# A change to a kernel

A Trainium2 kernel in Tile. Each change is traced through the code before it is run; then its result is given, and at the end why.

## The inputs

From the reference program:

~~~python
D_MODEL = 1024
BATCH = 1
SEQ = 256
DEPTH = 2
CHUNK = 64
N_A_LAYERS = DEPTH // 2
N_B_LAYERS = DEPTH - N_A_LAYERS
A_HEADS = 8
A_KEY_DIM = 128
A_VAL_DIM = D_MODEL // A_HEADS
A_FORGET_DIM = A_HEADS * A_KEY_DIM
A_IN_DIM = 2 * A_FORGET_DIM + 2 * D_MODEL
B_HEADS = 16
B_HEAD_DIM = D_MODEL // B_HEADS
B_DIM = B_HEADS * B_HEAD_DIM
B_PAST_CHUNKS = 8
B_BAND = (B_PAST_CHUNKS + 1) * CHUNK
REL_CLIP = 256
N_REL = REL_CLIP + CHUNK
FFN_DIM = -(-8 * D_MODEL // (3 * 256)) * 256
NORM_EPS = 1e-6
N_MOD = 6
MASK_VALUE = -1e30
MIN_FORGET = 1e-30
DEPTH_2 = 1
MEM_LEN = 256
EPS = 1e-6
HEAD_DIM = 64
ATTN_WIDTH = D_MODEL // 2
ATTN_Q_HEADS = ATTN_WIDTH // HEAD_DIM
ATTN_KV_HEADS = 2
ATTN_REP = ATTN_Q_HEADS // ATTN_KV_HEADS
KV_WIDTH = ATTN_KV_HEADS * HEAD_DIM
WINDOW = 128
ATTN_BLOCK = 128
SGU_WIDTH = D_MODEL - ATTN_WIDTH
SGU_GROUP_DIM = 64
SGU_GROUPS = SGU_WIDTH // SGU_GROUP_DIM
SGU_CHUNK = 128
IN_WIDTH = ATTN_WIDTH + 2 * KV_WIDTH + 2 * SGU_WIDTH
X_HEADS = 4
def setup_inputs(seed=0):
    out = dict(first_inputs(seed))
    for name, value in second_inputs(seed + 1).items():
        if name != "x":
            out[name + "_2"] = value
    return out
def setup_inputs(seed=0):
    import zlib
    import numpy as np
    out = dict(_drawn_inputs(seed))
    spreads = {}
    factors = {'norm_mix': 2.833,
     'a_out_norm': 3.177,
     'kv_norm': 8.0,
     'q_norm_2': 2.971,
     'attn_sinks_2': 3.686,
     'sgu_norm_2': 5.084,
     'norm_cross_2': 8.0,
     'norm_mem_2': 6.437,
     'cq_norm_2': 8.0,
     'ck_norm_2': 8.0,
     'norm_ffn_2': 8.0}
    for name, (base, spread) in spreads.items():
        noise = np.random.default_rng([zlib.crc32(name.encode()), seed]).standard_normal(out[name].shape)
        drawn = base * np.exp(spread * noise) if base else spread * noise
        out[name] = __import__('jax').numpy.asarray(drawn.astype(out[name].dtype))
    for name, factor in factors.items():
        out[name] = (out[name] * factor).astype(out[name].dtype)
    return out
~~~

## The kernel

This version passes the check below. Parts that the changes do not touch are left out, as marked.

~~~python
from collections import deque
from contextlib import ExitStack
from functools import partial
from itertools import chain, islice
import numpy as np
import concourse.bass as bass
import concourse.tile as tile
from concourse import mybir
from concourse.bass import ds
from concourse.masks import make_identity
F32 = mybir.dt.float32
F32R = mybir.dt.float32r
BF16 = mybir.dt.bfloat16
I32 = mybir.dt.int32
# ... lines 15 to 17 left out
AX = mybir.AxisListType
PSUM = bass.MemoryType.PSUM
DRAM = bass.MemoryType.DRAM
P = 128
D = 1024
T = 256
KC = D // P
# ... lines 25 to 27 left out
NE = 32
# ... lines 29 to 51 left out
COLS = {}
# ... lines 53 to 66 left out
def shape_constants():
# ... lines 68 to 70 left out
    for lv in LEVELS:
# ... lines 72 to 75 left out
        masks.append(np.tile(m, (4, 1)))
# ... lines 77 to 79 left out
    before = i < j
# ... lines 81 to 93 left out
def _build(ctx, tc, nc, A, out, dbg):
    cp = ctx.enter_context(tc.tile_pool(name="const", bufs=1))
    gs = ctx.enter_context(tc.tile_pool(name="stats", bufs=1))
    wp = ctx.enter_context(tc.tile_pool(name="weights", bufs=6))
    pa = ctx.enter_context(tc.tile_pool(name="acc", bufs=1, space=PSUM))
# ... lines 99 to 102 left out
    dense = ctx.enter_context(ExitStack())
    gp = dense.enter_context(tc.tile_pool(name="dense", bufs=1))
    side = ctx.enter_context(ExitStack())
    sp = side.enter_context(tc.tile_pool(name="side", bufs=1, side="right"))
# ... lines 107 to 110 left out
    crow = sp.tile([P, D], F32, tag="mt", name="crow", bufs=2)[0:1]
    nc.sync.dma_start(crow, A["rows"][:, ROWS["c"][0]:ROWS["c"][0] + D])
# ... lines 113 to 118 left out
    ones = cp.tile([P, P], F32, name="ones")
    nc.gpsimd.memset(ones, 1.0)
# ... lines 121 to 145 left out
    tp_ = [gp]
    def uid(s):
        ctr[0] += 1
        return f"{s}{ctr[0]}"
    wcount = [0]
    slots = [wp]
# ... lines 152 to 172 left out
    def split(raw, w=512, keep=lambda i: i):
        hi = gp.tile([P, w], F32R, tag="whi", name=uid("whi"), bufs=4)
        lo = gp.tile([P, w], F32R, tag="wlo", name=uid("wlo"), bufs=4)
        keep(nc.scalar.activation(hi, raw, AF.Copy))
        keep(nc.vector.tensor_sub(lo, raw, hi.bitcast(F32)))
        return hi, lo
    def mm3(o, lh, ll, rh, rl, first, last):
        nc.tensor.matmul(o, lh, rh, start=first, stop=False, skip_group_check=True)
        nc.tensor.matmul(o, lh, rl, start=False, stop=False, skip_group_check=True)
        nc.tensor.matmul(o, ll, rh, start=False, stop=last, skip_group_check=True)
    ring = deque(range(4))
    def acc_bank(shape):
        ring.rotate(-1)
        return pa.tile(shape, F32, tag=f"acc{ring[-1]}", name=uid("acc"))
# ... lines 187 to 232 left out
    def gemm_t(w, u, n=512, pool=None, ks=range(KC)):
        ps = [bank(pool) for _ in range(n // 256)]
        for _ in steps_t(w, u, ps, n, ks):
            pass
        return ps
    def flat2(pool=None):
        return [bank(pool).rearrange("p a b -> p (a b)") for _ in range(2)]
    def gemm_n(w, u, n=512, pool=None):
        ps = flat2(pool)
        for _ in steps_n(w, u, ps, n):
            pass
        return ps
    def small(tag, w=32, dt=F32, bufs=4):
        return gs.tile([P, w], dt, tag=tag, name=uid(tag), bufs=bufs)
# ... lines 247 to 257 left out
    def squares(src, n=512):
        sq = tp_[0].tile([P, n], F32, tag="sq", name=uid("sq"), bufs=2)
        nc.scalar.activation(sq, src, AF.Square)
        return sq
    def sum_squares(src, scale=None, pool=pm, tag="mm"):
        ss = pool.tile([P, T], F32, tag=tag, name=uid("ss"))
        for kk in range(4):
            sq = tp_[0].tile([P, 2, T], F32, tag="sq", name=uid("sq"), bufs=2)
            if scale is None:
                nc.scalar.activation(sq, src(kk), AF.Square)
            else:
                for k2 in range(2):
                    nc.scalar.activation(sq[:, k2, :], src(kk)[:, k2, :], AF.Square, scale=scale(2 * kk + k2))
            for k2 in range(2):
                nc.tensor.matmul(ss, ones, sq[:, k2, :], start=kk == 0 and k2 == 0, stop=kk == 3 and k2 == 1)
        return ss
    def new_u(pool=None):
        pool = pool or gp
        return (pool.tile([P, KC, T], F32R, tag="uh", name=uid("uh")),
                pool.tile([P, KC, T], F32R, tag="ul", name=uid("ul")))
    def put_u(u, k, src, gain, r, shift=None, keep=lambda i: i):
# ... lines 279 to 281 left out
        if shift is None:
            nc.scalar.activation(hi, t, AF.Copy)
# ... lines 284 to 287 left out
    def put_hl(hi, lo, src):
        nc.scalar.activation(hi, src, AF.Copy)
        nc.vector.tensor_sub(lo, src, hi.bitcast(F32))
    def hpair(kk):
        return h[:, 2 * kk:2 * kk + 2, :]
    table("silu_and_others")
    sqs = gp.tile([P, 2, T], F32, tag="sq", name="sqs", bufs=2)
    for kk in range(4):
        sq = gp.tile([P, 2, T], F32, tag="whi", name=uid("sq"), bufs=4) if kk else sqs
        nc.scalar.activation(sq, hpair(kk), AF.Square)
        if kk:
            nc.vector.tensor_add(sqs, sqs, sq)
    cb = sp.tile([P, D], F32, name="cb")
    for i in range(2):
        ps = bank(pa).rearrange("p a b -> p (a b)")
        nc.tensor.matmul(ps, ones[0:1, :], crow[:, i * 512:i * 512 + 512], start=True, stop=True)
        nc.scalar.activation(cb[:, i * 512:i * 512 + 512], ps, AF.Silu)
    modr = gp.tile([P, 14, 8], F32, name="modr")
    modc = gp.tile([P, 14, 8], F32, name="modc")
    def mod_row(w, g, j, keep=lambda i: i):
        keep(nc.vector.scalar_tensor_tensor(w, w, 1.0, cb, op0=ALU.mult, op1=ALU.mult, accum_out=modr[:, g, j:j + 1]))
    def mod_queue(g, gain=None):
        def one(j):
            w = sp.tile([P, D], F32, tag="mt", name=uid("mt"), bufs=2)
# ... lines 312 to 315 left out
        for j in range(8):
            rows_.append((g, partial(one, j)))
    def mod_need(g):
        while any(x == g for x, _ in rows_):
            rows_.popleft()[1]()
    def mod_bias(g):
        o, _ = COLS["modb"]
# ... lines 323 to 329 left out
    def residual(kk, ps, gate=None):
        if gate is None:
            nc.vector.tensor_add(hpair(kk), ps, hpair(kk))
        else:
            for k2 in range(2):
                k = 2 * kk + k2
                nc.vector.scalar_tensor_tensor(h[:, k, :], ps[:, k2, :], gate(k), h[:, k, :], op0=ALU.mult, op1=ALU.add)
# ... lines 337 to 343 left out
    def norm(outs):
        r = inv_rms(sum_squares(hpair), D)
# ... lines 346 to 349 left out
    memv_d = dp.tile([P, 2, D], F32, name="memv_d")
    um = (sp.tile([P, KC, T], F32R, name="umh"), sp.tile([P, KC, T], F32R, name="uml"))
    def mem_prepare():
        m = []
        for i in range(2):
            m.append(sp.tile([P, 4, T], F32, tag="mt", name=uid("mt"), bufs=2))
            nc.sync.dma_start(m[i], A["memT"][i * 512:i * 512 + 512].rearrange("(k p) t -> p k t", p=P))
        r = inv_rms(sum_squares(lambda kk: m[kk // 2][:, 2 * (kk % 2):2 * (kk % 2) + 2, :], None, pb, "bg"), D)
        for k in range(KC):
            late.append(partial(put_u, um, k, m[k // 4][:, k % 4, :], col("nmem", k), r))
# ... lines 360 to 363 left out
    def mem_k(hd):
        for _ in mem_k_steps(hd):
            pass
    def mem_k_steps(hd):
# ... lines 368 to 374 left out
        nc.scalar.activation(e, ps, AF.Copy)
        sq = squares(e)
        ss = pb.tile([P, T], F32, tag="bg", name=uid("ss"))
        for c in range(2):
            nc.tensor.matmul(ss, ones, sq[:, c * T:(c + 1) * T], start=c == 0, stop=c == 1)
# ... lines 380 to 383 left out
    def mem_v(c):
        for _ in mem_v_steps(c):
            pass
    def mem_v_steps(c, pool=pb):
# ... lines 388 to 394 left out
        nc.scalar.activation(e, ps, AF.Copy)
        nc.sync.dma_start(memv_d[:, :, c * 256:c * 256 + 256], e)
    fc = gp.tile([P, 3, 8], F32, name="fc")
# ... lines 398 to 403 left out
    for k2 in range(2):
        nc.tensor.matmul(ss, ones, sqs[:, k2, :], start=k2 == 0, stop=k2 == 1)
    r = inv_rms(ss, D)
    u = new_u()
    gb = gp.tile([P, 8], F32, name="gb")
# ... lines 409 to 412 left out
    fps = [[bank(pa) for _ in range(2)] for _ in range(2)]
# ... lines 414 to 418 left out
    def u_row(k):
        wm = wslot(D)
# ... lines 421 to 432 left out
        t = gp.tile([P, T], F32, tag="ut", name=uid("ut"), bufs=2)
# ... lines 434 to 440 left out
    def w_split(n):
        raw = ws[n // 4][:, 0, (2, 3, 0, 1)[n % 4] * 512:][:, :512]
        hi = gp.tile([P, 512], F32R, tag="whi", name=uid("whi"), bufs=4)
        lo = gp.tile([P, 512], F32R, tag="wlo", name=uid("wlo"), bufs=4)
        parts.append((hi, lo))
        keep(nc.scalar.activation(hi, raw, AF.Copy))
# ... lines 447 to 449 left out
    for _ in chain(islice(row_ := u_row(0), 3), w_split(0), row_, w_split(1), w_split(2)):
# ... lines 451 to 463 left out
    with tc.tile_pool(name="hgrn", bufs=1, reuse_waits="tile") as hp:
# ... lines 465 to 479 left out
        v = hp.tile([P, 2, D], F32, name="v")
        at = hp.tile([P, 8, 3, P], F32, name="at")
# ... lines 482 to 566 left out
        def v_steps(c):
            ps = flat2(pa)
            yield from steps_n(a_in(c), u, ps, whole=whole)
            for tt in range(2):
                nc.scalar.activation(v[:, tt, (c - 4) * 512:(c - 4) * 512 + 512], ps[tt], AF.Copy)
# ... lines 572 to 601 left out
        for _ in fill:
# ... lines 603 to 607 left out
        for hf in range(2):
            ss = small("oss", 8)
            pos = []
            for tt in range(2):
                po = acc_bank([P, 4, P]) if hf else pm.tile([P, 4, P], F32, tag="mm", name=uid("po"))
                pos.append(po)
# ... lines 614 to 619 left out
                for j in range(4):
                    sq = hp.tile([P, P], F32, tag="osq", name=uid("osq"), bufs=2)
                    nc.scalar.activation(sq, po[:, j, :], AF.Square, accum_out=ss[:, 4 * tt + j:4 * tt + j + 1])
            r = inv_rms(ss, P, 8, pool=gs)
            for tt in range(2):
# ... lines 625 to 633 left out
                nc.scalar.activation(oT[0][o], tp, AF.Copy, scale=col("aon"))
# ... lines 635 to 641 left out
    def ffn(layer, shift, scale, gate, filler):
# ... lines 643 to 646 left out
        with tc.tile_pool(name=f"ffn{layer}", bufs=2, reuse_waits="tile") as fp, \
                tc.tile_pool(name=f"fw{layer}", bufs=6, reuse_waits="tile") as fw:
            slots[:] = [fw] * 6 + [wp] * 6
            wcount[0] = 0
            acc = [bank(pa) for _ in range(4)]
            def second(bk, wo, hh, hl):
                for f2, half in ((0, 0), (1, 0), (0, 1), (1, 1)) if bk == 10 else ((0, 0), (0, 1), (1, 0), (1, 1)):
                        fc = bk * 2 + f2
                        hi, lo = split(wo[(bk % 2) * 2 + f2][:, half * 512:half * 512 + 512])
                        for j in range(4):
                            sl = slice(j * P, j * P + P)
                            mm3(acc[2 * half + j // 2][:, j % 2, :], hi[:, sl], lo[:, sl], hh[:, f2, :], hl[:, f2, :],
# ... lines 659 to 661 left out
            for bk in range(11):
                w = wtile([win[:, bk * 256:bk * 256 + 256], win[:, FFN + bk * 256:FFN + bk * 256 + 256]])
                if bk % 2 == 0:
                    nf = 4 if bk < 10 else 2
                    wo = wtile(wout[bk * 256:bk * 256 + nf * P, :], nf, D)
# ... lines 667 to 679 left out
            for kk in range(4):
                residual(kk, acc[kk], mcol(gate))
# ... lines 682 to 690 left out
    with tc.tile_pool(name="band", bufs=1, reuse_waits="tile") as bp:
        u = new_u()
        u1 = new_u(bp)
        r = inv_rms(sum_squares(hpair), D)
        for k in range(KC):
            put_u(u, k, h[:, k, :], mcol(13)(k), r, mcol(12)(k))
            pause(1 if k else 6)
            late.append(partial(put_u, u1, k, h[:, k, :], mcol(7)(k), r, mcol(6)(k)))
# ... lines 699 to 704 left out
        v = bp.tile([P, 2, D], F32, name="v1")
        nc.gpsimd.memset(qz[64:128, 0::2, :], 0.0)
        nc.gpsimd.memset(qz[0:64, 1::2, :], 0.0)
        def k_out(c, i, ps):
            nc.scalar.activation(kT[:, 4 * c + 2 * i:4 * c + 2 * i + 2, :], ps[i], AF.Copy)
        def v_out(c, tt, ps):
            nc.scalar.activation(v[:, tt, c * 512:c * 512 + 512], ps[tt], AF.Copy)
        def q_out(c, i, ps):
            h0 = 8 * c + 4 * i
            for e in range(2):
                rows = slice(64 * e, 64 * e + 64)
                nc.scalar.activation(qz[rows, h0 + e:h0 + 4:2, :], ps[i][rows], AF.Copy, scale=0.125)
        for c in range(2):
            ps = gemm_n(wtile(A["kv_w"][:, D + c * 512:D + c * 512 + 512]), u, pool=pa)
# ... lines 719 to 728 left out
        def pair(j):
            mx = small("mx", 16, bufs=4)
            ss_ = []
            for e in range(2):
# ... lines 733 to 740 left out
                for tt in range(2):
# ... lines 742 to 745 left out
                    ss_.append((s, nk))
# ... lines 747 to 755 left out
            for e in range(2):
# ... lines 757 to 765 left out
                else:
                    nc.scalar.activation(pT, ptp, AF.Copy)
# ... lines 768 to 774 left out
        wo, accs, outs, held = [], [], [], []
        def start_half(half):
            wo.append(wtile(A["b_w_o"][:, half * 512:half * 512 + 512]))
            accs.append([bank(pa) for _ in range(2)])
            outs.append(steps_t(wo[half], oT, accs[half]))
            if half == 0:
                held.extend([ring.pop(), ring.pop()])
            else:
                ring.extend(held)
        for step, ops in enumerate(FS):
            for _ in range(2):
# ... lines 786 to 797 left out
        for _ in memk:
            pass
        mod_need(8)
        for half in range(2):
            if len(outs) == half:
                start_half(half)
            for _ in outs[half]:
# ... lines 805 to 812 left out
    with tc.tile_pool(name="blk2", bufs=1, reuse_waits="tile") as bp:
# ... lines 814 to 818 left out
        r = inv_rms(sum_squares(hpair, lambda k: fc[:, 1, k:k + 1]), D, eps=1)
# ... lines 820 to 839 left out
        def q_out(i, ps):
            sq = squares(ps[i])
            ss = pm.tile([P, 512], F32, tag="mm", name=uid("ss"))
            nc.tensor.matmul(ss, two, sq, start=True, stop=True)
# ... lines 844 to 848 left out
        def kv_out(ps):
            sq = squares(ps[:, 0, :], T)
            ss = pb.tile([P, T], F32, tag="bg", name=uid("ss"))
            nc.tensor.matmul(ss, two, sq, start=True, stop=True)
            vT = bp.tile([P, T], F32, name="vT2")
            nc.scalar.activation(vT, ps[:, 1, :], AF.Copy)
# ... lines 855 to 860 left out
        def x1_update():
            r1 = inv_rms(sum_squares(hpair), D, pool=bp)
# ... lines 863 to 866 left out
        def ug_steps():
# ... lines 868 to 879 left out
            nc.scalar.activation(uT[:, 2:4, :], pt, AF.Copy)
            nc.scalar.activation(g[:, :, 0:256], pn, AF.Copy)
# ... lines 882 to 890 left out
            png.append(pn)
        def pair(j):
            mx = small("mx2", 24, bufs=4)
            ss_ = []
            for e in range(2):
# ... lines 896 to 900 left out
                for tt in range(2):
# ... lines 902 to 905 left out
                    ss_.append((s, nk))
# ... lines 907 to 919 left out
            for e in range(2):
# ... lines 921 to 928 left out
                else:
                    nc.scalar.activation(pT, ptp, AF.Copy)
# ... lines 931 to 935 left out
        def gating():
            vcs = []
            for tt in range(2):
                ss1 = small("ss1", 4)
# ... lines 940 to 944 left out
                vcs.append(vc)
            yield
            ssb = pb.tile([P, T], F32, tag="bg", name=uid("ss"))
            for pp in range(2):
# ... lines 949 to 961 left out
                sq = squares(sv)
                for p2 in range(2):
                    nc.tensor.matmul(ssb, ones, sq[:, p2 * T:(p2 + 1) * T], start=pp == 0 and p2 == 0, stop=pp == 1 and p2 == 1)
# ... lines 965 to 975 left out
        nc.scalar.activation(uT[:, 0:2, :], ps[1], AF.Copy)
        png = []
        fill = ug_steps()
        def fills(n):
            for _ in range(n):
# ... lines 981 to 986 left out
        for step, n in enumerate(GN):
            if step == 2:
                poa = [bank(pa) for _ in range(2)]
# ... lines 990 to 995 left out
        for kk in range(2):
            sq = squares(poa[kk])
            for k2 in range(2):
                nc.tensor.matmul(ssa, ones, sq[:, k2 * T:(k2 + 1) * T], start=kk == 0 and k2 == 0, stop=kk == 1 and k2 == 1)
        fills(100)
        memv = mem_v_steps(3, pm)
        for _ in range(MB):
# ... lines 1003 to 1015 left out
        for half in range(2):
            ps = [bank(pa) for _ in range(2)]
            halves.append((ps, steps_t(wtile(A["w_out"][:, half * 512:half * 512 + 512]), u, ps)))
        for i in range(8):
            next(halves[i // 4][1])
            for _ in range(GI[i]):
                next(gate_steps, None)
            next(x1, None)
        for half in range(2):
            for _ in halves[half][1]:
# ... lines 1026 to 1029 left out
    if True:
# ... lines 1031 to 1034 left out
        def load_head(hd):
            if hd < 4:
                mkv.append([bp.tile([P, 2, T], F32, tag=x, name=uid(x), bufs=2) for x in ("mk", "mv")])
# ... lines 1038 to 1041 left out
        bp = cross.enter_context(tc.tile_pool(name="cross", bufs=1, reuse_waits="tile"))
# ... lines 1043 to 1046 left out
        before = kconst(mc, "before")
# ... lines 1048 to 1055 left out
        def q_out(hd, ps):
            sq = squares(ps)
            ss = pm.tile([P, T], F32, tag="mm", name=uid("ss"))
            for c in range(2):
                nc.tensor.matmul(ss, ones, sq[:, c * T:(c + 1) * T], start=c == 0, stop=c == 1)
# ... lines 1061 to 1064 left out
        def head(hd):
            mx = small("mx3", 8, bufs=4)
            ss_ = []
            for tt in range(2):
# ... lines 1069 to 1072 left out
                nc.vector.tensor_reduce(mx[:, tt:tt + 1], ps, AX.X, ALU.max, negate=True)
                nc.scalar.activation(s, ps, AF.Exp, bias=mx[:, tt:tt + 1], accum_out=mx[:, 2 + tt:3 + tt])
                ss_.append(s)
# ... lines 1076 to 1084 left out
            nc.scalar.activation(pT, ptp, AF.Copy)
# ... lines 1086 to 1104 left out
        for half in range(2):
            acc = [bank(pa) for _ in range(2)]
            co.append((acc, steps_t(wtile(A["w_co"][:, half * 512:half * 512 + 512]), oT, acc)))
# ... lines 1108 to 1122 left out
        ssn = small("ssn", 4, bufs=1)
# ... lines 1124 to 1132 left out
        def row_squares(half, tt):
            ps = rows[half, tt]
            sq = gp.tile([P, 512], F32, tag="sq", name=uid("sq"), bufs=2)
            nc.scalar.activation(sq, ps, AF.Square, accum_out=ssn[:, 2 * half + tt:2 * half + tt + 1])
        xg = {}
        def row_copy(half, tt):
            xg[half, tt] = gp.tile([P, 512], F32, tag="wlo", name=uid("xg"), bufs=4)
            nc.scalar.activation(xg[half, tt], rows[half, tt], AF.Copy)
        for _ in range(4):
# ... lines 1142 to 1149 left out
        for _ in co[1][1]:
# ... lines 1151 to 1166 left out
    if True:
        slots[:] = [ra] * NA + [rw] * (NR - 1) + [wp] * 2 + [cw] * 3 + [wp] * 4 + [(gp, "uh"), (gp, "ul"), rw, (cp, "h")]
        wcount[0] = 0
        top, two = (small(x, 16, bufs=1).rearrange("p (t e) -> p t e", t=2) for x in ("top", "tl"))
        gidx, eidx = (small(x, 16, U32, 1).rearrange("p (t e) -> p t e", t=2) for x in ("gidx", "lidx"))
# ... lines 1172 to 1175 left out
        ng = small("og", 8, bufs=1).rearrange("p (t g) -> p t g", t=2)
        nc.vector.tensor_tensor(ng, iota[:, None, 0:4].to_broadcast([P, 2, 4]), gidx[:, :, 0:1].to_broadcast([P, 2, 4]), op=ALU.not_equal)
        misc = gp.tile([P, 4, 2, NE], F32, tag="rms_r256", name="misc", bufs=2)
        sel, oh, rk, gw = (misc[:, i] for i in range(4))
# ... lines 1180 to 1185 left out
        o12 = gp.tile([P, 4, 2, NE], F32, tag="rms_r256", name="o12", bufs=2)[:, 0:2].rearrange("p a b e -> p b a e")
        nc.vector.tensor_tensor(o12, iota[:, None, None, 0:NE].to_broadcast([P, 2, 2, NE]),
                                eidx[:, :, 0:2, None].to_broadcast([P, 2, 2, NE]), op=ALU.is_equal)
        nc.vector.tensor_add(oh, o12[:, :, 0, :], o12[:, :, 1, :])
        rn = inv_rms(ssn[:, 0:2], D, 2, pool=gs, keep=keep)
        acc = [bank(pa) for _ in range(4)]
        def inject(kk):
            for k2 in range(2):
                keep(nc.tensor.matmul(acc[kk][:, k2, :], ident, h[:, 2 * kk + k2, :], start=k2 == 0, stop=False, skip_group_check=True))
        for kk in range(NI):
            inject(kk)
        rps = pm.tile([P, 3, NE], F32, tag="mm", name=uid("rk"))
        nc.tensor.matmul(rps[:, 0:2, :], before, oh, start=True, stop=False, skip_group_check=True)
        nc.tensor.matmul(rps[:, 1, :], ones, oh[:, 0, :], start=False, stop=True, skip_group_check=True)
        nc.vector.scalar_tensor_tensor(rk, rps[:, 0:2, :], 1.0, oh, op0=ALU.add, op1=ALU.mult)
        def select(es):
            gsel = gp.tile([P, 2, 2, CAP], F32, tag="rms_v256", name=uid("gsel"))
            for tt in range(2):
                nc.vector.tensor_tensor(gsel[:, tt], rk[:, tt, es, None].to_broadcast([P, 2, CAP]),
                                        iota[:, None, 1:CAP + 1].to_broadcast([P, 2, CAP]), op=ALU.is_equal)
            return gsel
        gsel = select(slice(0, 2))
        lgg = small("lgg", 8, bufs=1).rearrange("p (t e) -> p t e", t=2)
        nc.vector.tensor_copy(lgg, lg[:, :, 0:4])
        for kk in range(NI, 4):
            inject(kk)
        low.close()
        pr = ctx.enter_context(tc.tile_pool(name="ring", bufs=4, space=PSUM, reuse_waits="tile"))
        def ring(shape):
            return pr.tile(shape, F32, tag="r", name=uid("r"))
        def gather(gsel, g):
            xe = [gp.tile([P, 4, P], F32, tag="sq", name=uid("xe"), bufs=2) for _ in range(2)]
            yield [x[:, k, :] for x in xe for k in range(4)]
            for k0 in range(0, KC, g):
                ps = ring([P, g, P])
                for k in range(k0, k0 + g):
                    for tt in range(2):
                        keep(nc.tensor.matmul(ps[:, k - k0, :], xg[k // 4, tt][:, k % 4 * P:k % 4 * P + P],
                                              gsel[:, tt].rearrange("p e s -> p (e s)"), start=tt == 0, stop=tt == 1))
                for k in range(k0, k0 + g):
                    nc.scalar.activation(xe[k // 4][:, k % 4, :], ps[:, k - k0, :], AF.Copy, scale=col("nf2", k))
                yield
        def load_in(src, n=4):
            w = {}
            for nm in ("w1", "w3"):
                for kh in range(2):
                    ts = [wslot(512) for _ in range(2)]
                    for k in range(0, 4, n):
                        for e in range(2):
                            k0 = (4 * kh + k) * P
                            nc.sync.dma_start(ts[e][:, k:k + n, :], src(nm, e)[k0:k0 + n * P].rearrange("(k p) n -> p k n", p=P))
                    for e in range(2):
                        for k in range(4):
                            w[nm, e, 4 * kh + k] = ts[e][:, k, :]
            return w
        def load_out(src, cuts=(0, 512, D)):
            w = {}
            for o, o2 in zip(cuts, cuts[1:]):
                if o % 512 == 0:
                    ts = [wslot(512) for _ in range(2)]
                for e in range(2):
                    nc.sync.dma_start(ts[e][:, :, o % 512:o % 512 + o2 - o], src("w2", e)[:, o:o2].rearrange("(k p) n -> p k n", p=P))
                    for c in range(4):
                        w[e, o // 512, c] = ts[e][:, c, :]
            return w
        def hidden(w, xe, rs, feed=(), ahead=(), between=None, n=512):
            feed, ahead = iter(feed), iter(ahead)
            hps = [ring([P, 512]) for _ in range(2)]
            for i, nm in enumerate(("w1", "w3")):
                for k in range(KC):
                    for e in range(2):
                        keep(nc.tensor.matmul(hps[i][e * 64:e * 64 + 64, :], xe[k][:, e * 64:e * 64 + 64],
                                              w[nm, e, k], start=k == 0, stop=k == KC - 1))
                    for _ in range(next(ahead, 0)):
                        next(feed, None)
                    if i == 0 and k == 1 and between:
                        between()
            rs = rs()
            hs = gp.tile([P, 512], F32, tag="whi", name=uid("hs"), bufs=4)
            nc.scalar.activation(hs, hps[0], AF.Silu, scale=rs)
# ... lines 1266 to 1273 stand in the diff
                    keep(nc.tensor.transpose(tp[:, c, :], hs[:, (o + c) * P:(o + c) * P + P], ident))
                nc.scalar.activation(hT[:, o:o + n], tp, AF.Copy)
            return hT
        def outputs(w, hT, scat, cuts=(0, 512, D), last=False, done=None):
            def scatter(o, o2, ys):
                for k in range(o // P, o2 // P):
                    keep(nc.tensor.matmul(acc[k // 2][:, k % 2, :], ys[:, k * P - o:k * P - o + P], scat,
                                          start=False, stop=last, skip_group_check=True))
                if done and o2 % 256 == 0:
                    done(o2 // 256 - 1)
            after = None
            for o, o2 in zip(cuts, cuts[1:]):
                n = o2 - o
                yp = ring([P, n])
                for c in range(4):
                    for e in range(2):
                        keep(nc.tensor.matmul(yp[e * 64:e * 64 + 64, :], hT[:, c, e * 64:e * 64 + 64],
                                              w[e, o // 512, c][:, o % 512:o % 512 + n], start=c == 0, stop=c == 3))
                ys = gp.tile([P, 512], F32, tag="whi", name=uid("ys"), bufs=4)
                nc.scalar.activation(ys[:, :n], yp, AF.Copy)
                if after:
                    after()
                after = partial(scatter, o, o2, ys)
            return after
        def scatter_matrix(gsel, es):
            gwt = gp.tile([P, 2, 2, CAP], F32, tag="rms_t256", name=uid("gwt"))
            for tt in range(2):
                nc.vector.tensor_mul(gwt[:, tt], gsel[:, tt], gw[:, tt, es, None].to_broadcast([P, 2, CAP]))
            tp = ring([P, T + 1])
            for tt in range(2):
                keep(nc.tensor.matmul(tp[:, T:], gsel[:, tt].rearrange("p e s -> p (e s)"), rn[:, tt:tt + 1], start=tt == 0, stop=tt == 1))
            for tt in range(2):
                keep(nc.tensor.transpose(tp[:, tt * P:tt * P + P], gwt[:, tt].rearrange("p e s -> p (e s)"), ident))
            sc = gp.tile([P, T + 1], F32, tag="ut", name=uid("sc"), bufs=2)
            nc.vector.tensor_copy(sc, tp)
# ... lines 1309 to 1318 stand in the diff
            next(feed)
        gt = small("gt", 16, bufs=1).rearrange("p (a t) -> p a t", t=2)
        eg = small("eg", 8, bufs=1).rearrange("p (t e) -> p t e", t=2)
        nc.vector.scalar_tensor_tensor(gt[:, 0, :], top[:, :, 0], -1.0, rn, op0=ALU.mult, op1=ALU.mult)
        for tt in range(2):
            nc.scalar.activation(eg[:, tt], lgg[:, tt], AF.Exp, scale=rn[:, tt:tt + 1], bias=gt[:, 0, tt:tt + 1],
                                 accum_out=gt[:, 1, tt:tt + 1])
        nc.vector.reciprocal(gt[:, 2, :], gt[:, 1, :])
        nc.vector.tensor_sub(gt[:, 3, :], two[:, :, 1], two[:, :, 0])
        nc.vector.tensor_mul(gt[:, 3, :], gt[:, 3, :], rn)
        nc.scalar.activation(gt[:, 4, :], gt[:, 3, :], AF.Exp)
        nc.vector.tensor_scalar_add(gt[:, 5, :], gt[:, 4, :], 1.0)
        nc.vector.reciprocal(gt[:, 5, :], gt[:, 5, :])
        nc.vector.tensor_mul(gt[:, 6, :], gt[:, 5, :], gt[:, 2, :])
        nc.vector.tensor_mul(gt[:, 7, :], gt[:, 4, :], gt[:, 5, :])
        nc.vector.tensor_mul(gt[:, 7, :], gt[:, 7, :], gt[:, 2, :])
        for tt in range(2):
            nc.vector.tensor_scalar_mul(o12[:, tt, 0, :], o12[:, tt, 0, :], gt[:, 6, tt:tt + 1])
# ... lines 1337 to 1368 stand in the diff
                feed = gather(gsel, 4)
                xe = next(feed)
                next(feed)
# ... lines 1372 to 1379 stand in the diff
                with tc.For_i(0, NE, 2) as e0:
                    gsel = select(ds(e0, 2))
                    xe, *_ = gather(gsel, 4)
                    sc, rs = scatter_matrix(gsel, ds(e0, 2))
                    wcount[0] = 0
                    src = lambda nm, e: A[nm][ds(e0 + e, 1)].rearrange("o k n -> (o k) n")
                    hT = turned(hidden(load_in(src), xe, lambda: rs))
                    outputs(load_out(src), hT, sc, last=True)()
            for kk in range(4):
                write(kk)
def arrange(inputs):
    g = {k: np.asarray(v) for k, v in inputs.items()}
    a = {}
    a["modT"] = np.ascontiguousarray(np.concatenate([g["mod_w"][0].T, g["mod_w"][1].T, g["kv_mod_w"].T]).reshape(14, D, D))
    pair = np.concatenate([np.concatenate([np.arange(64) + 64 * j, np.arange(64) + 64 * (j + 4)]) for j in range(4)])
    vec = {"nm0": g["norm_mix"][0], "nf0": g["norm_ffn"][0], "nm1": g["norm_mix"][1], "nf1": g["norm_ffn"][1],
           "kvn": g["kv_norm"], "lb": g["a_lb"][0], "modb": np.concatenate([g["mod_b"][0], g["mod_b"][1], g["kv_mod_b"]]),
           "aon": g["a_out_norm"][0],
           "nm2": g["norm_mix_2"], "qn": np.tile(g["q_norm_2"], 2), "kn": np.tile(g["k_norm_2"], 2),
           "ona": g["out_norm_attn_2"][pair], "ons": g["out_norm_sgu_2"], "ncr": g["norm_cross_2"],
           "nmem": g["norm_mem_2"], "cqn": g["cq_norm_2"], "ckn": g["ck_norm_2"], "nf2": g["norm_ffn_2"],
           "fin": g["final_norm"]}
    a["cols"] = np.ascontiguousarray(np.concatenate([vec[n].reshape(COLS[n][1], P).T for n in COLS], 1))
    rows = {"c": g["c"][0], "sgun": g["sgu_norm_2"], "sink": g["attn_sinks_2"]}
    a["rows"] = np.ascontiguousarray(np.concatenate([rows[n] for n in ROWS])[None])
    a["consts"] = shape_constants()
    a["xT"] = np.ascontiguousarray(g["x"][0].T)
    a["memT"] = np.ascontiguousarray(g["mem_2"][0].T)
    for n in ("ffn_w_in", "ffn_w_out", "kv_w"):
        a[n] = np.ascontiguousarray(g[n])
    for n in ("a_w_in", "a_w_out", "b_w_q", "b_w_o"):
        a[n] = np.ascontiguousarray(g[n][0])
    for n in ("w_cq", "w_ck", "w_cv", "w_co", "w1", "w3", "w2", "sgu_b"):
        a[n] = np.ascontiguousarray(g[n + "_2"])
    wi = g["w_in_2"]
    a["w_in"] = np.ascontiguousarray(np.concatenate([wi[:, pair], wi[:, 512:]], 1))
    wo = g["w_out_2"]
    a["w_out"] = np.ascontiguousarray(np.concatenate([wo[pair], wo[512:]]))
    rb = g["b_rel_bias"][0]
    rel = np.arange(T)[None, :] - P - np.arange(P)[:, None]
    a["relb"] = np.ascontiguousarray(rb[np.clip(rel, -256, 63) + 256].transpose(2, 0, 1))
    a["sgu_wT"] = np.ascontiguousarray(g["sgu_w_2"].transpose(0, 2, 1))
    a["wr"] = np.ascontiguousarray(np.concatenate(
        [g["w_router_group_2"], g["w_router_group_2"], g["w_router_expert_2"].transpose(1, 0, 2).reshape(D, NE),
        ], 1))
    return a
def kernel(**inputs):
    import concourse.bacc as bacc
    from concourse.bass_utils import run_bass_kernel_spmd
    arrays = arrange(inputs)
    nc = bacc.Bacc("TRN2", target_bir_lowering=False, num_devices=1)
    A = {n: nc.dram_tensor("in_" + n, a.shape, mybir.dt.from_np(a.dtype), kind="ExternalInput").ap()
         for n, a in arrays.items()}
    o = nc.dram_tensor("out_y", (D, T), F32, kind="ExternalOutput").ap()
    with tile.TileContext(nc) as tc:
        build(tc, A, o)
    r = run_bass_kernel_spmd(nc, [{"in_" + n: a for n, a in arrays.items()}], core_ids=[0])
    return np.ascontiguousarray(r.results[0]["out_y"].T)[None]
~~~

## The check

Each version is built for the chip and then run in the instruction-level simulator with its race detector on. The run must end, and the outputs must be finite and agree with the reference within bounds. A version can fail by a data race, a semaphore race, a deadlock, NaN or inf, wrong values, a read of memory that it has not written, or a refusal by the build. The simulator fills memory that was never written with NaN and refuses most reads of bytes that still belong to an earlier tile. Tile gives a tile its slot at its first write; tiles of one tag take their slots in the order in which the code first writes them, while other ready work may be reordered; a deadlock over slots is found when the kernel is built. The race detector takes semaphore waits and drains, with what follows from them, as order. Queue order serves between TensorE's matmuls and transposes, except in the row-tile case below; on another engine it does not order a compute instruction's write after an earlier compute instruction's read, whatever the distance. It also counts as data races, when nothing orders them, two engines on one PSUM bank and 32-partition quadrant, reads included; two matmuls from different row tiles of one tiling mode into one bank and quadrant; and two Pool instructions in which different Q7 cores both read or both write the same 16 partitions, the cores being counted from each operand's start partition. A wait on an engine's compute instruction covers its earlier compute instructions. Most reads of SBUF or PSUM bytes last written under another tensor's name are refused, padding included.

## Change 1, to the kernel above

~~~diff
--- before.py
+++ after.py
@@ -1266,8 +1266,8 @@
             for o in range(0, 512, n):
                 nc.vector.scalar_tensor_tensor(hs[:, o:o + n], hps[1][:, o:o + n], rs, hs[:, o:o + n], op0=ALU.mult, op1=ALU.mult)
             return hs
-        def turned(hs, n=4):
-            hT = gp.tile([P, 4, P], F32, tag="whi", name=uid("hT"), bufs=4)
+        def turned(hs, n=4, tag="whi"):
+            hT = gp.tile([P, 4, P], F32, tag=tag, name=uid("hT"), bufs=4)
             for o in range(0, 4, n):
                 tp = ring([P, n, P])
                 for c in range(n):
@@ -1309,10 +1309,11 @@
             return sc[:, :T], sc[:, T:]
         outv = out.rearrange("(k p) t -> p k t", p=P)
         def write(kk):
-            t = gp.tile([P, 2, T], F32, tag="sq", name=uid("o"), bufs=2)
-            nc.scalar.activation(t[:, 0, :], acc[kk][:, 0, :], AF.Copy)
-            nc.vector.tensor_copy(t[:, 1, :], acc[kk][:, 1, :])
-            nc.sync.dma_start(outv[:, 2 * kk:2 * kk + 2, :], t)
+            t = [gp.tile([P, T], F32, tag="wlo", name=uid("o"), bufs=4) for _ in range(2)]
+            nc.scalar.activation(t[0], acc[kk][:, 0, :], AF.Copy)
+            nc.vector.tensor_copy(t[1], acc[kk][:, 1, :])
+            for k2 in range(2):
+                nc.sync.dma_start(outv[:, 2 * kk + k2, :], t[k2])
         feed = gather(gsel, 1)
         xe = next(feed)
         for _ in range(AH[0]):
@@ -1337,32 +1338,26 @@
             nc.vector.scalar_tensor_tensor(gw[:, tt, :], o12[:, tt, 1, :], gt[:, 7, tt:tt + 1], o12[:, tt, 0, :],
                                            op0=ALU.mult, op1=ALU.add)
         tap("gw", gw)
-        cnt = small("cnt", 8, F32, 1)
-        cps = ring([P, NE])
-        nc.tensor.matmul(cps, ones, oh[:, 0, :], start=True, stop=False)
-        nc.tensor.matmul(cps, ones, oh[:, 1, :], start=False, stop=True)
-        nc.vector.tensor_reduce(cnt[:, 0:1], cps, AX.X, ALU.max)
-        cnti = small("cnti", 1, I32, 1)
-        nc.vector.tensor_copy(cnti, cnt[:, 0:1])
-        most = nc.values_load(cnti[0:1, 0:1], min_val=0, max_val=T)
         def weights(e0):
             return lambda nm, e: A[nm][e0 + e]
         ahead, after = AH[1:], None
         sc = rs = None
+        held = []
         for e0 in range(0, NE, 2):
-            last = e0 == NE - 2
-            cuts = (0, 256, 512, 768, 896, D) if last else (0, 512, D)
+            last, late2 = e0 == NE - 2, e0 >= NE - 4
             w = load_in(weights(e0), LK if last else 4)
-            w2 = load_out(weights(e0), cuts)
+            if not late2:
+                w2 = load_out(weights(e0))
             if e0 == 0:
                 sr = []
                 hs = hidden(w, xe, lambda: sr.extend(scatter_matrix(gsel, slice(0, 2))) or sr[1], feed, ahead)
                 sc, rs = sr
             else:
                 hs = hidden(w, xe, lambda: rs, between=after, n=256 if last else 512)
+                after = None
             scat = sc
             if last:
-                hT = turned(hs, 2)
+                hT = turned(hs, 2, "wlo")
             else:
                 es = slice(e0 + 2, e0 + 4)
                 gsel = select(es)
@@ -1372,8 +1367,23 @@
                 hT = turned(hs)
                 next(feed)
                 sc, rs = scatter_matrix(gsel, es)
-            after = outputs(w2, hT, scat, cuts, last, write if last else None)
-        after()
+            if late2:
+                held.append((hT, scat))
+            else:
+                after = outputs(w2, hT, scat)
+            if e0 == 0:
+                cnt = small("cnt", 8, F32, 1)
+                cps = ring([P, NE])
+                nc.tensor.matmul(cps, ones, oh[:, 0, :], start=True, stop=False)
+                nc.tensor.matmul(cps, ones, oh[:, 1, :], start=False, stop=True)
+                nc.vector.tensor_reduce(cnt[:, 0:1], cps, AX.X, ALU.max)
+                cnti = small("cnti", 1, I32, 1)
+                nc.vector.tensor_copy(cnti, cnt[:, 0:1])
+                most = nc.values_load(cnti[0:1, 0:1], min_val=0, max_val=T)
+        cuts = (0, 512, D), (0, 256, 512, 768, 896, D)
+        w2 = [load_out(weights(NE - 4 + 2 * i), cuts[i]) for i in range(2)]
+        outputs(w2[0], *held[0])()
+        outputs(w2[1], *held[1], cuts[1], True, write)()
         with tc.If(most > CAP):
             with tc.For_i(CAP, T, CAP):
                 nc.vector.tensor_scalar_add(rk, rk, -float(CAP))
~~~

### Trace

1. The diff, hunk by hunk.
 - `turned` gains `tag="whi"`; hT is now `gp.tile([P, 4, P], F32, tag=tag, bufs=4)`, in tag "whi" or "wlo" of pool `gp`.
 - `write(kk)`: one "sq" tile of [P, 2, T] becomes two "wlo" tiles of [P, T], with two output DMAs.
 - The count block (`cnt`, `cps`, `cnti`, `most`) leaves its place before the loop and runs at the end of trip `e0 == 0`; it touches one bank of `ring`, and two tiles of `gs`.
 - The loop: `late2` is true for e0 = 28 and 30; w2 is not loaded there, `after` is cleared after `hidden`, and `(hT, scat)` goes into `held`.
 - The last trip calls `turned(hs, 2, "wlo")`.
 - After the loop: two `load_out` calls, then two `outputs` calls, the second with `cuts[1], True, write`.
 - The `tc.If(most > CAP)` block itself is unchanged.

2. Loop control, first trips. At e0 = 0: `late2` is False, w2 is loaded, `hidden` consumes `feed` and `ahead`, `sc, rs = sr`, and `after = outputs(w2, hT, scat)` returns the pending scatter for columns 512 to 1024. At e0 = 2, `between=after` runs that scatter at `i == 0 and k == 1`, then `after = None`, then a new one is set. Does any scatter get lost or run twice? At e0 = 28 `between` runs the one left by e0 = 26 and `after` becomes None; at e0 = 30 `between` is None and `and between` skips it. Then `outputs(w2[0], *held[0])()` runs all of expert pair 28, and the second call all of pair 30. Each pair is scattered once.

3. The arguments of the last two calls. `outputs(w, hT, scat, cuts, last, done)` receives `(w2[1], hT30, scat30, cuts[1], True, write)`. The cuts 0, 256, 512, 768, 896, 1024 give `done(0)`, `done(1)`, `done(2)`; at o2 = 896, 896 % 256 = 128, so no call; at 1024, `done(3)`. In `load_out`, new tiles are taken at o = 0 and o = 512 only, and the slices fit 512 columns. This closes.

4. The moved count. `oh` is written by `nc.vector.tensor_add(oh, ...)` well before and is not changed in the visible code of the loop; `cps` is [P, 32] fp32 in one bank of `ring`, started with `start=True` and completed by the second matmul. `most` is defined once, before the If uses it. `cnti` is I32 and written before `values_load`. No dependence on the old position is visible.

5. Held scatter matrices. `sc` has tag "ut" with bufs=2. The one used at e0 = 28 is made in trip 26, the one for 30 in trip 28. Both stay live until the final outputs. Trip 30 takes the `last` branch and makes no third. Two slots for two live tiles, so this closes; the overflow loop's tile comes after both.

6. Tag "whi", 4 slots, from trip 28: hs28, hT28 (held), hs30, then ys tiles. hs28 dies with its transposes, and hs30 with its own. At most hT28 is held for long, and each ys is freed by its scatter. The order of first writes is hs28, hT28, hs30, ys..., and each has a slot whose release needs only earlier work. This tag closes.

7. Weight tiles. `load_in` takes 8 slots per trip and `load_out` 4. Trips 28 and 30 take 16, then the two late `load_out` calls take 8. The slots list names `wslot` tiles whose allocation body is left out; their earlier users finish in `hidden` or in the `outputs` of an earlier trip, and w2 is not needed by any `hidden`. No loop of waits is seen there.

8. Tag "wlo". Who already holds it? `xg[half, tt] = gp.tile([P, 512], F32, tag="wlo", name=uid("xg"), bufs=4)`. `gather` reads `xg[k // 4, tt]` for k = 0..7 and tt = 0, 1, hence keys (0,0), (0,1), (1,0), (1,1): four tiles, in four slots. All of "wlo" is occupied while the four live. The previous code placed nothing visible in this tag after them: hT was in "whi" and the `write` tile in "sq".

9. Question: are the xg tiles dead by trip 30? Within the unrolled loop the last gather is made in trip 28, for `es = slice(30, 32)`. If that were the last reader, hT30 could take the slot of the first xg. However, the overflow block holds `xe, *_ = gather(gsel, 4)` inside `tc.For_i(0, NE, 2)` inside `tc.If(most > CAP)`. These are traced as instructions regardless of the runtime value of `most`, and they read all four xg tiles. A tile's release depends on all its accessors, so each xg slot is released only after the If block.

10. Question: could the If block be scheduled before hT30 to free the slot? The block is one discrete unit. Its `outputs(load_out(src), hT, sc, last=True)()` accumulates into `acc[k // 2]`, the same PSUM tiles that `outputs(w2[1], *held[1], ...)` wrote, and its `write(kk)` reads `acc`. These come after the main outputs in program order, so they depend on them. The main outputs read hT30: `hT[:, c, e * 64:e * 64 + 64]` feeds yp, ys and the scatter into acc.

11. The circle is thus: the first write of hT30 (`nc.scalar.activation(hT[:, o:o + n], tp, AF.Copy)`) needs a "wlo" slot; the slot needs the release of an xg; the release needs the If block's gathers; the If block needs the scatters of trip 30; those need hT30. No reordering of ready work cuts it.

12. The new `write` has the same trouble independently. Its `t` tiles, two per kk and eight in all before the If, also have tag "wlo" and are written at `done(...)`. The If block's own `write` reads and the accumulation into `acc` must follow the first `write`'s reads of `acc` (write after read), and the xg slots are free only after the If. So even without hT30, the first `write` tile has no slot.

13. Remaining check: operand legality. `t[0]` is [P, T] from `acc[kk][:, 0, :]` on ScalarE and `t[1]` on VectorE, both PSUM to SBUF; the DMA goes SBUF to DRAM into `outv[:, 2 * kk + k2, :]`, [P, T]. All are legal. hT30 at [P, 4, P] fp32 is 2 KiB per partition, the size of an xg tile, so the pool does not grow.

14. Weighing. The control flow, held tiles and count move all close. The "wlo" tag needs a fifth live tile with four slots, and its release lies behind work that needs that tile; this holds on every schedule and is met when the slots are assigned at build. The forecast is a slot deadlock at hT of trip e0 = 30, with the `write` tiles as a second instance.

Verdict before the run: it deadlocks (chance of passing: 4 in 100).

### Result

The version deadlocked.

~~~text
DeadlockException: Deadlock detected!
Tile hT2481_13740 (needed by I-13744, InstActivation from kernel.py::1275) is waiting for a slot of tag 'wlo' of pool 'dense' (bufs=4); all of that tag's slots are held by xg2002_11471, xg2003_11473, xg2006_11485, xg2007_11487.
If the tiles on a line above must be live at the same time, raise bufs= for their tag or give some of them another tag.
  line 1444, in kernel: with tile.TileContext(nc) as tc:
~~~

## Trying a fix

Steps 8 to 12 found it: hT2481_13740 is hT of trip e0 = 30, and the holders xg2002_11471, xg2003_11473, xg2006_11485 and xg2007_11487 fill "wlo" of pool "dense". Both `turned(hs, 2, "wlo")` and the `write` tiles need tags whose tiles die before the If.

~~~diff
--- before.py
+++ after.py
@@ -1310,5 +1310,5 @@
         outv = out.rearrange("(k p) t -> p k t", p=P)
         def write(kk):
-            t = [gp.tile([P, T], F32, tag="wlo", name=uid("o"), bufs=4) for _ in range(2)]
+            t = [gp.tile([P, T], F32, tag="sq", name=uid("o"), bufs=2) for _ in range(2)]
             nc.scalar.activation(t[0], acc[kk][:, 0, :], AF.Copy)
             nc.vector.tensor_copy(t[1], acc[kk][:, 1, :])
@@ -1358,5 +1358,5 @@
             scat = sc
             if last:
-                hT = turned(hs, 2, "wlo")
+                hT = turned(hs, 2)
             else:
                 es = slice(e0 + 2, e0 + 4)
~~~

In "whi", the two held hT tiles leave two slots; hs of trip 30 dies at its transposes, and the pair-28 `outputs` needs exactly two ys tiles, so four suffice. In "sq", the last xe tiles die in `hidden` of trip 30, and each `write` tile is freed by its DMA. No pool grows. The remaining risk is the reordered weight slots, whose `wslot` body is left out, or a fault hidden behind the deadlock. Chance of passing: 88 in 100.

The patched version passed the check.

The run confirms that both tags close and that the reordered weight slots, left open in the forecast, meet no deadlock; it tests neither hunk alone, and the patched version was not run on a chip. The patch cures the fault. It leaves the `tag` parameter of `turned` at its default in every printed call, and with two "sq" slots at most two output tiles, as many as one kk takes, can hold slots at once. No other printed place needs mending.

## Why change 1 failed

A tile's release depends on all its accessors, so a read traced inside `tc.If` holds the slot whatever `most` turns out to be. Before the change, the last trip's hT was in "whi" and the output tiles in "sq", whose earlier tiles are done before the If, so the long-lived xg tiles stood in nobody's way.

On a chip. The build stops while the instructions are being ordered, so no program exists and nothing reaches a chip.

The trace in hindsight. Steps 8 to 11 decided it, and they hold: the full tag, the late readers in the If block, and that block's dependence on the trip-30 scatter.

Step 12's second instance was not reached by the failing run; the patch moves those tiles out of "wlo" as well. Step 7 rests on the left-out body of `wslot`; the pass of the patched version shows no weight-slot deadlock at build.

To carry over. When a tile moves to another tag, list every live holder of that tag's slots and find its last reader, including readers inside a later `tc.If` block. If the holders leave no slot free, the moved tile needs a holder whose last reader does not depend on it.
